# A change to a kernel

A Trainium2 kernel in raw Bass. Each change is traced through the code before it is run; then its result is given, and at the end why.

## The inputs

From the reference program:

~~~python
D_MODEL = 1024
BATCH = 1
SEQ = 512
DEPTH = 1
HEAD_DIM = 64
NSA_HEADS = 8
NSA_KV_HEADS = 2
NSA_REP = NSA_HEADS // NSA_KV_HEADS
CMP_LEN = 32
CMP_STRIDE = 16
CMP_HID = 256
SEL_LEN = 64
SEL_TOPN = 16
WINDOW = 512
SEL_FORCE = 1e4
MLA_HEADS = 8
Q_LORA = 256
KV_LORA = 128
QK_NOPE = 64
QK_ROPE = 32
V_DIM = 64
ROPE_THETA = 10000.0
N_BUCKETS = 32
MAX_DISTANCE = 2048
PEER_HEADS = 8
PEER_NKEYS = 128
PEER_EXPERTS = PEER_NKEYS * PEER_NKEYS
PEER_QDIM = 256
PEER_TOPK = 16
PEER_CHUNK = 128
Q_BLOCK = 128
EPS = 1e-6
NEG = -1e30
NSA_WIDTH = NSA_HEADS * HEAD_DIM
MLA_WIDTH = MLA_HEADS * V_DIM
KV_WIDTH = NSA_KV_HEADS * HEAD_DIM
IN_SIZES = (NSA_WIDTH,) + (KV_WIDTH,) * 6 + (3 * NSA_HEADS, Q_LORA, KV_LORA, QK_ROPE)
IN_TOTAL = NSA_WIDTH + 6 * KV_WIDTH + 3 * NSA_HEADS + Q_LORA + KV_LORA + QK_ROPE
kernel_name = "hymba_nsa_mla_peer_block"
_drawn_inputs = setup_inputs
def setup_inputs(seed: int = 0) -> dict:
    key = jax.random.key(seed)
    k = jax.random.split(key, 26)
    L = DEPTH
    def nrm(kk, shape, scale):
        return jax.random.normal(kk, shape, jnp.float32) * scale
    def gain(kk, shape):
        return 1.0 + 0.05 * jax.random.normal(kk, shape, jnp.float32)
    positions = (jnp.arange(SEQ, dtype=jnp.int32)[None, :]
                 + jax.random.randint(k[1], (BATCH, 1), 0, 4096, dtype=jnp.int32))
    return {
        "x": nrm(k[0], (BATCH, SEQ, D_MODEL), 1.0),
        "positions": positions,
        "norm1_g": gain(k[2], (L, D_MODEL)),
        "w_in": nrm(k[3], (L, D_MODEL, IN_TOTAL), D_MODEL ** -0.5),
        "cmp_pos": nrm(k[4], (L, CMP_LEN, HEAD_DIM), 0.1),
        "cmp_k_w1": nrm(k[5], (L, CMP_LEN * HEAD_DIM, CMP_HID), (CMP_LEN * HEAD_DIM) ** -0.5),
        "cmp_k_w2": nrm(k[6], (L, CMP_HID, HEAD_DIM), CMP_HID ** -0.5),
        "cmp_v_w1": nrm(k[7], (L, CMP_LEN * HEAD_DIM, CMP_HID), (CMP_LEN * HEAD_DIM) ** -0.5),
        "cmp_v_w2": nrm(k[8], (L, CMP_HID, HEAD_DIM), CMP_HID ** -0.5),
        "t5_bias": nrm(k[9], (N_BUCKETS, NSA_HEADS), 0.5),
        "q_norm_g": gain(k[10], (L, Q_LORA)),
        "w_q_up": nrm(k[11], (L, Q_LORA, MLA_HEADS * (QK_NOPE + QK_ROPE)), Q_LORA ** -0.5),
        "kv_norm_g": gain(k[12], (L, KV_LORA)),
        "w_kv_up": nrm(k[13], (L, KV_LORA, MLA_HEADS * (QK_NOPE + V_DIM)), KV_LORA ** -0.5),
        "grp_norm_nsa": gain(k[14], (L, NSA_WIDTH)),
        "grp_norm_mla": gain(k[15], (L, MLA_WIDTH)),
        "w_out": nrm(k[16], (L, NSA_WIDTH + MLA_WIDTH, D_MODEL), (NSA_WIDTH + MLA_WIDTH) ** -0.5),
        "norm2_g": gain(k[17], (L, D_MODEL)),
        "peer_wq": nrm(k[18], (L, D_MODEL, PEER_HEADS * PEER_QDIM), D_MODEL ** -0.5),
        "peer_keys1": nrm(k[19], (L, PEER_NKEYS, PEER_QDIM // 2), (PEER_QDIM // 2) ** -0.5),
        "peer_keys2": nrm(k[20], (L, PEER_NKEYS, PEER_QDIM // 2), (PEER_QDIM // 2) ** -0.5),
        "peer_u": nrm(k[21], (L, PEER_EXPERTS, D_MODEL), D_MODEL ** -0.5),
        "peer_v": nrm(k[22], (L, PEER_EXPERTS, D_MODEL), PEER_HEADS ** -0.5),
        "final_g": gain(k[23], (D_MODEL,)),
    }
def setup_inputs(seed=0):
    import zlib
    import numpy as np
    out = dict(_drawn_inputs(seed))
    spreads = {}
    factors = {}
    for name, (base, spread) in spreads.items():
        noise = np.random.default_rng([zlib.crc32(name.encode()), seed]).standard_normal(out[name].shape)
        drawn = base * np.exp(spread * noise) if base else spread * noise
        out[name] = jnp.asarray(drawn.astype(out[name].dtype))
    for name, factor in factors.items():
        out[name] = (out[name] * factor).astype(out[name].dtype)
    return out
~~~

## The kernel

This version passes the check below. Parts that the changes do not touch are left out, as marked.

~~~python
from contextlib import ExitStack
import numpy as np
import concourse.bass as bass
from concourse import mybir
F32 = mybir.dt.float32
F32R = mybir.dt.float32r
BF16 = mybir.dt.bfloat16
I32 = mybir.dt.int32
U32 = mybir.dt.uint32
ALU = mybir.AluOpType
ACT = mybir.ActivationFunctionType
X = mybir.AxisListType.X
P = 128
D = 1024
S = 512
QT = S // P
KD = D // P
DH = 64
HEADS = 8
GROUPS = 2
NSA_W = HEADS * DH
CMP_LEN, CMP_STRIDE, CMP_HID = 32, 16, 256
N_CMP = (S - CMP_LEN) // CMP_STRIDE + 1
# ... lines 24 to 30 left out
EPS = 1e-6
NEG = -1e30
BUCKETS = 32
R_CQ, R_CKV, R_VS, R_VW, R_KR, R_G = 0, 256, 384, 512, 640, 672
ROW_W = 696
C_KC, C_VC, C_KS, C_KW, C_Q = 0, 1, 2, 3, 4
# ... lines 37 to 50 left out
class Region:
    def __init__(self, nc, start, end):
        self.nc, self.at, self.end = nc, start, end
    def take(self, name, shape, dt=F32):
        size = int(np.prod(shape[1:])) * (2 if dt == BF16 else 4)
        tensor = self.nc.alloc_sbuf_tensor_at(name, shape, dt, offset=self.at)
        self.at += (size + 31) // 32 * 32
        assert self.at <= self.end, (name, self.at, self.end)
        return tensor
def project(nc, io, m, psum):
    with ExitStack() as ctx:
        sb = m.scratch().take
        def sem(name):
            return ctx.enter_context(nc.semaphore(name))
        xn = m.late().take("xn", [P, QT, D])
# ... lines 66 to 70 left out
        pairs = m.mla_values().take("pairs", [P, 2, GROUPS, S])
# ... lines 72 to 83 left out
        stat = sb("stat", [P, 4, 4])
        lat = sb("lat", [P, QT, 384])
        junk = sb("junk", [P, D])
# ... lines 87 to 99 left out
        neg_ok, eye_ok, ones_ok = sem("neg_ok"), sem("eye_ok"), sem("ones_ok")
        block = ctx.enter_context(nc.Block())
# ... lines 102 to 307 left out
def latents(nc, io, m, psum):
    with ExitStack() as ctx:
        sb = m.scratch().take
        def sem(name):
            return ctx.enter_context(nc.semaphore(name))
# ... lines 313 to 326 left out
        block = ctx.enter_context(nc.Block())
        @block.scalar
        def _(act):
            for t in range(QT):
                act.wait_ge(up_mm, t + 1)
                for b in range(2):
                    act.activation(qf[:, t, 4 * b:4 * b + 4, :].rearrange("p h d -> p (h d)"),
                                   psum[:, 4 * (t % 2) + b, 0:4 * QK], ACT.Copy).then_inc(upq_ok, 1)
            act.activation(m.gate[:, :, :], m.rows[:, :, R_G:ROW_W], ACT.Exp, scale=-1.0).then_inc(gate_e, 1)
            act.wait_ge(red_ok, 1)
            act.activation(trig[:, :, :, :].rearrange("p c t d -> p (c t d)"),
                           red[:, :, :].rearrange("p c n -> p (c n)"), ACT.Sin).then_inc(trig_ok, 1)
            for u in range(0, 2 * HEADS, 2):
                act.wait_ge(qkT_mm, u + 1)
                act.activation(m.qmT[:, u // 2, :], psum[0:QK, u % 8, :], ACT.Copy).then_inc(qkT_a, 1)
        @block.vector
        def _(dve):
            chain = [0]
            def link(ins):
                chain[0] += 1
                ins.then_inc(step, 1)
                dve.wait_ge(step, chain[0])
# ... lines 349 to 357 left out
            src = ang[:, :, :].rearrange("p t d -> p (t d)").unsqueeze(1).to_broadcast([P, 2, QT * HALF])
            for c in (TWO_PI_HI, TWO_PI_MID, TWO_PI_LO):
                link(dve.scalar_tensor_tensor(out=red[:, :, :], in0=turns[:, :, :], scalar=-c, in1=src,
                                              op0=ALU.mult, op1=ALU.add))
                src = red[:, :, :]
# ... lines 363 to 375 left out
            for n, (xx, tt) in enumerate(((k1, cos), (k2, sin), (k1, sin), (k2, cos))):
                dve.tensor_tensor(kpart[:, n], xx, tt, ALU.mult).then_inc(step, 1)
# ... lines 378 to 385 left out
            for t in range(QT):
# ... lines 387 to 389 left out
                for n, (xx, tt) in enumerate(((q1, cos_t), (q2, sin_t), (q1, sin_t), (q2, cos_t))):
                    dve.tensor_tensor(part[:, n, t], xx, tt, ALU.mult).then_inc(step, 1)
                    chain[0] += 1
            dve.wait_ge(step, chain[0])
            for t in range(QT):
                dve.tensor_tensor(qf[:, t, :, NOPE:NOPE + HALF], part[:, 0, t], part[:, 1, t], ALU.subtract
                                  ).then_inc(q_rot, 1)
                dve.tensor_tensor(qf[:, t, :, NOPE + HALF:QK], part[:, 2, t], part[:, 3, t], ALU.add).then_inc(q_rot, 1)
# ... lines 398 to 401 left out
        def _(pe):
# ... lines 403 to 416 left out
            pe.wait_ge(k_rot, QT)
            pe.wait_ge(q_rot, 2 * QT)
            for u in range(2 * HEADS):
                if u >= 8:
                    pe.wait_ge(qkT_a if u % 2 == 0 else qkT_v, (u - 8) // 2 + 1)
                for t in range(QT):
                    mm = pe.transpose(psum[0:QK, u % 8, t * P:(t + 1) * P], (qf if u % 2 == 0 else kf)[:, t, u // 2, :],
                                      m.eye[:, :])
                mm.then_inc(qkT_mm, 1)
def attend(nc, io, m, psum):
# ... lines 427 to 439 stand in the diff
            return ctx.enter_context(nc.semaphore(name))
# ... lines 441 to 468 stand in the diff
                i, b, h = units[u]
                if u >= S_N:
                    pe.wait_ge(s_in, u - S_N + 1)
                bank, q = psum[:, S_BANK + u % S_N, :], slice(i * P, (i + 1) * P)
                if b == 0:
                    r = slice(h * DH, (h + 1) * DH)
                    for n in range(4):
                        mm = pe.matmul(bank[:, n * N_CMP:(n + 1) * N_CMP], m.qT[r, n, q], m.kcT[r, :],
                                       start=True, stop=True)
                elif b < 3:
                    r = slice(h // 4 * DH, (h // 4 + 1) * DH)
                    mm = pe.matmul(bank[:, 0:(i + 1) * P], m.qT[r, h % 4, q], m.kT[r, b - 1, 0:(i + 1) * P],
                                   start=True, stop=True)
                else:
                    mm = pe.matmul(bank[:, 0:(i + 1) * P], m.qmT[:, h, q], m.kmT[:, h, 0:(i + 1) * P],
                                   start=True, stop=True)
# ... lines 485 to 491 stand in the diff
                    if b == 0:
# ... lines 493 to 523 stand in the diff
                if 2 <= s < n_units + 2:
                    turn(s - 2)
                if s >= 3:
# ... lines 527 to 533 stand in the diff
                    if s >= 3:
                        act.wait_ge(t_mm, s - 2)
                    if b == 0:
                        act.activation(pr[:, s % 3, 0:4 * N_CMP], sc[:, s % 3, 0:4 * N_CMP], ACT.Exp).then_inc(e_ok, 1)
# ... lines 538 to 546 stand in the diff
            def link(ins):
# ... lines 548 to 574 stand in the diff
                    if s >= 3:
                        dve.wait_ge(e_ok, s - 2)
                    bank, w = psum[:, S_BANK + s % S_N, :], (i + 1) * P
                    j0 = S - w
                    if b == 0:
                        out = sc[:, s % 3, 0:4 * N_CMP].rearrange("p (h n) -> p h n", h=4)
                        c0 = S - P + CMP_LEN - 1 - i * P
                        bias = m.bias[:, 4 * h:4 * h + 4, c0:c0 + (N_CMP - 1) * CMP_STRIDE + 1:CMP_STRIDE]
                        link(dve.tensor_tensor(out, bank[:, 0:4 * N_CMP].rearrange("p (h n) -> p h n", h=4), bias,
                                               ALU.add))
                        link(dve.tensor_reduce(top[:, s, :], out, X, ALU.max))
                        dve.tensor_tensor(out, out, top[:, s, :].unsqueeze(2).to_broadcast([P, 4, N_CMP]),
                                          ALU.subtract).then_inc(s_in, 1)
                    elif b < 3:
                        dve.tensor_tensor_reduce(sc[:, s % 3, 0:w], bank[:, 0:w], m.bias[:, h, j0:S], -1.0, 3.0e38,
                                                 ALU.add, ALU.min, top[:, s, 0:1]).then_inc(s_in, 1)
                    else:
                        dve.tensor_tensor_reduce(sc[:, s % 3, 0:w], bank[:, 0:w], m.mask[:, j0:S], -MLA_SCALE, 3.0e38,
# ... lines 593 to 722 stand in the diff
    for k in range(KD):
        for w, x in ((w_hi, x_hi), (w_hi, x_lo), (w_lo, x_hi)):
            mm = pe.matmul(bank, w[:, k, :], x[:, k, :], start=(i == 0), stop=(i == n - 1))
            i += 1
    return mm
def peer_scores(nc, io, m, psum):
    with ExitStack() as ctx:
        sb = m.scratch().take
        def sem(name):
            return ctx.enter_context(nc.semaphore(name))
        raw = sb("wq_raw", [P, 2, KD, P])
        hi = sb("wq_hi", [P, 2, KD, P], F32R)
        lo = sb("wq_lo", [P, 2, KD, P], F32R)
# ... lines 736 to 739 left out
        hi_ok, lo_ok, q_mm, q_ok, s_mm, s_ok = (
            sem("wqhi_ok"), sem("wqlo_ok"), sem("pq_mm"), sem("pq_ok"), sem("ps_mm"), sem("ps_ok"))
        block = ctx.enter_context(nc.Block())
        rounds = PH
        @block.sync
        def _(sp):
            sp.dma_start(keys[:, :, :], io.keysT).then_inc(keys_in, 16)
            for c in range(2):
                sp.dma_start(raw[:, c], io.wq[c]).then_inc(raw_in[c], 16)
            with sp.Fori(1, rounds) as h:
                for c in range(2):
                    sp.wait_ge(lo_ok, 2 * h - 1 + c)
                    sp.dma_start(raw[:, c], io.wq[bass.ds(2 * h + c, 1)].rearrange("o p k n -> p (o k) n")
                                 ).then_inc(raw_in[c], 16)
        @block.scalar
        def _(act):
            def split(h, c):
                act.wait_ge(raw_in[c], 16 * h + 16)
                act.activation(hi[:, c].rearrange("p k n -> p (k n)"), raw[:, c].rearrange("p k n -> p (k n)"),
                               ACT.Copy).then_inc(hi_ok, 1)
            split(0, 0)
            split(0, 1)
            def queries(h, c):
                act.wait_ge(q_mm, 2 * h + 1 + c)
                act.activation(qp[:, c, :], psum[:, c, :], ACT.Copy).then_inc(q_ok, 1)
# ... lines 765 to 771 left out
        def _(dve):
            def split(h, c):
                dve.wait_ge(hi_ok, 2 * h + 1 + c)
                dve.tensor_tensor(lo[:, c].rearrange("p k n -> p (k n)"), raw[:, c].rearrange("p k n -> p (k n)"),
                                  hi[:, c].rearrange("p k n -> p (k n)").bitcast(F32), ALU.subtract).then_inc(lo_ok, 1)
# ... lines 777 to 792 left out
        def _(pe):
# ... lines 794 to 818 left out
def experts(nc, io, m, psum):
    with ExitStack() as ctx:
        sb = m.scratch().take
        def sem(name):
            return ctx.enter_context(nc.semaphore(name))
        raw = sb("u_raw", [P, 2, KD, P])
        hi = sb("u_hi", [P, 2, KD, P], F32R)
        lo = sb("u_lo", [P, 2, KD, P], F32R)
# ... lines 827 to 829 left out
        hi_ok, lo_ok, a_mm, a_ok = sem("uhi_ok"), sem("ulo_ok"), sem("a_mm"), sem("a_ok")
# ... lines 831 to 833 left out
        hot_ok, is1_ok, w_mm, w_ok, w_out = sem("hot_ok"), sem("is1_ok"), sem("w_mm"), sem("w_ok"), [sem("w_out0"), sem("w_out1")]
        iota_ok = sem("iota_ok")
        block = ctx.enter_context(nc.Block())
# ... lines 837 to 845 left out
        def _(sp):
# ... lines 847 to 882 left out
        def _(pool):
            pool.iota(m.iota[:, :], pattern=[[1, P]], base=0, channel_multiplier=0,
                      allow_small_or_imprecise_dtypes=True).then_inc(iota_ok, 1)
            pool.iota(m.iota4[:, :, :], pattern=[[1, P], [0, QUAD]], base=0, channel_multiplier=0,
                      allow_small_or_imprecise_dtypes=True).then_inc(iota_ok, 1)
        @block.scalar
        def _(act):
            def split(r, c):
                act.wait_ge(raw_in[c], 16 * r + 16)
                act.activation(hi[:, c].rearrange("p k n -> p (k n)"), raw[:, c].rearrange("p k n -> p (k n)"),
                               ACT.Copy).then_inc(hi_ok, 1)
# ... lines 894 to 938 left out
        def _(dve):
            def split(r, c):
                dve.wait_ge(hi_ok, 2 * r + 1 + c)
                dve.tensor_tensor(lo[:, c].rearrange("p k n -> p (k n)"), raw[:, c].rearrange("p k n -> p (k n)"),
                                  hi[:, c].rearrange("p k n -> p (k n)").bitcast(F32), ALU.subtract).then_inc(lo_ok, 1)
            STEPS = 14
            low = -3.0e38
            def route(r):
                n = [0]
                def link(ins, before_max=False):
                    n[0] += 1
                    ins.then_inc(r_step, 1)
                    dve.wait_ge(r_step, r * STEPS + n[0])
                    if before_max:
                        dve.memset(m.pause[:, :], 0.0)
# ... lines 954 to 977 left out
                for c in range(2):
                    ins = dve.tensor_tensor(m.pick[:, c], m.rcf[:, c, :].unsqueeze(2).to_broadcast([P, TOPK, TOPK]),
                                            m.iota[:, 0:TOPK].unsqueeze(1).to_broadcast([P, TOPK, TOPK]), ALU.is_equal)
                link(ins)
                for c in range(2):
                    ins = dve.tensor_tensor(m.pick[:, c], m.pick[:, c],
# ... lines 984 to 1021 left out
            def hots(r, n, first=False):
# ... lines 1023 to 1031 left out
                for g in range(3):
                    ins = dve.tensor_tensor(m.hot1[:, n % 2, g], m.is1[:, n % 2], row(m.slot_gate[:, g]), ALU.mult)
# ... lines 1034 to 1083 left out
def combine(nc, io, m, psum):
    with ExitStack() as ctx:
        sb = m.scratch().take
        def sem(name):
            return ctx.enter_context(nc.semaphore(name))
        raw, x2, fg = m.v_raw, m.x2_back, m.final_gain
        hi = sb("v_hi", [P, 2, D], F32R)
        lo = sb("v_lo", [P, 2, D], F32R)
# ... lines 1092 to 1097 left out
        junk = early.take("fjunk", [P, D])
        stat = early.take("fstat", [P, 4, QT])
# ... lines 1100 to 1102 left out
        vhi_ok, vlo_ok, wa_ok, wahi_ok, walo_ok, o_mm = (
# ... lines 1104 to 1106 left out
        block = ctx.enter_context(nc.Block())
        @block.sync
        def _(sp):
# ... lines 1110 to 1135 left out
        def _(pool):
# ... lines 1137 to 1155 left out
        def _(act):
            def split(r, c, first=False):
                act.wait_ge(v_in[c], 16 * r + 16)
                if not first:
                    act.wait_ge(o_mm, 2 * r - 1 + c)
                act.activation(hi[:, c, :], raw[:, c, :], ACT.Copy).then_inc(vhi_ok, 1)
                act.wait_ge(wa_ok, 2 * r + 1 + c)
                act.activation(wa_hi[:, c, :], wa[:, c, :], ACT.Copy).then_inc(wahi_ok, 1)
# ... lines 1164 to 1176 left out
        def _(dve):
            def split(r, c, first=False):
                dve.wait_ge(ag_in[c], 32 * r + 32)
                if not first:
                    dve.wait_ge(walo_ok, 2 * r - 1 + c)
                    dve.wait_ge(wahi_ok, 2 * r - 1 + c)
                dve.tensor_tensor(wa[:, c, :], acts[:, c, :], gates[:, c, :], ALU.mult).then_inc(wa_ok, 1)
                dve.wait_ge(vhi_ok, 2 * r + 1 + c)
                dve.tensor_tensor(lo[:, c, :], raw[:, c, :], hi[:, c, :].bitcast(F32), ALU.subtract).then_inc(vlo_ok, 1)
                dve.wait_ge(wahi_ok, 2 * r + 1 + c)
                dve.tensor_tensor(wa_lo[:, c, :], wa[:, c, :], wa_hi[:, c, :].bitcast(F32), ALU.subtract
                                  ).then_inc(walo_ok, 1)
# ... lines 1189 to 1208 left out
        def _(pe):
            def tile(r, c, first=False, last=False):
                pe.wait_ge(vlo_ok, 2 * r + 1 + c)
                pe.wait_ge(walo_ok, 2 * r + 1 + c)
                for t in range(QT):
                    ts = slice(t * P, (t + 1) * P)
                    for b in range(2):
                        bs = slice(b * S, (b + 1) * S)
# ... lines 1217 to 1219 left out
                mm.then_inc(o_mm, 1)
# ... lines 1221 to 1227 left out
def hymba_peer_layer(nc, io, until=6):
    KB = 1024
    m = Memory()
    base = (nc.sbuf_base + 63) // 64 * 64
    end = nc.sbuf_usable_end
    shared = base + 1 * KB
    late = shared + 32 * KB
    rows = late + 16 * KB
    rest = rows + 16 * KB
    top = Region(nc, base, shared)
    m.eye = top.take("eye", [P, P])
    m.iota = top.take("iota", [P, P])
    m.early = lambda: Region(nc, shared, late)
    m.late = lambda: Region(nc, late, rows)
# ... lines 1242 to 1244 left out
    m.seen = kept.take("seen", [P, 1])
    m.bias = kept.take("bias", [P, HEADS, BIAS_W])
    m.rows = kept.take("rows", [P, QT, ROW_W])
# ... lines 1248 to 1250 left out
    m.vc = kept.take("vc", [N_CMP, GROUPS * DH])
    m.gate = kept.take("gate", [P, QT, 3 * HEADS])
    m.lstat = kept.take("lstat", [P, 3, 2 * QT])
    m.lsum = kept.take("lsum", [P, QT])
    m.inv = kept.take("inv", [P, HALF])
    m.pos = kept.take("pos", [P, QT], I32)
    values_at = kept.at
    m.mla_values = lambda: Region(nc, values_at, values_at + 8 * KB)
    m.vm = kept.take("vm", [P, QT, HEADS * DH])
    attend_free = kept.at
# ... lines 1261 to 1268 stand in the diff
            return m
        early = m.early()
# ... lines 1271 to 1285 stand in the diff
        m.dense = Region(nc, late, end).take("dense", [P, 2, NKEYS, CHUNK])
        after = late + 2 * NKEYS * CHUNK * 4
        before = Region(nc, late, after)
        m.ps = before.take("peer_s", [P, QT * PH * 2, NKEYS])
        m.cur = before.take("cur", [P, 2, NKEYS])
        m.cur2 = before.take("cur2", [P, 2, NKEYS])
        m.best = before.take("best", [P, 2, TOPK])
        m.where = before.take("where", [P, 2, TOPK], U32)
# ... lines 1294 to 1303 left out
        m.scratch = lambda: Region(nc, after, end)
# ... lines 1305 to 1321 left out
        m.v_in = [own.enter_context(nc.semaphore("v_in0")), own.enter_context(nc.semaphore("v_in1"))]
        m.x2_in = own.enter_context(nc.semaphore("x2_in"))
        m.scratch = lambda: Region(nc, slots.at, end)
# ... lines 1325 to 1327 left out
        m.scratch = lambda: Region(nc, ahead.at, late + NKEYS * CHUNK * 4)
# ... lines 1329 to 1338 left out
def layout(inputs):
# ... lines 1340 to 1347 left out
    q, kc, vc, ks, vs, kw, vw, gates, cq, ckv, kr = cuts
    q = q.reshape(D, GROUPS, HEADS // GROUPS, DH).transpose(0, 2, 1, 3).reshape(D, NSA_W)
    kv_up = a["w_kv_up"][0].reshape(KV_LORA, HEADS, 2, NOPE).transpose(0, 2, 1, 3).reshape(KV_LORA, -1)
    pairs = a["cmp_pos"][0].reshape(LP, P).T
# ... lines 1352 to 1368 left out
        "w_out": tiles(a["w_out"][0]),
# ... lines 1370 to 1376 left out
class Dram:
    def __init__(self, nc, arrays):
# ... lines 1379 to 1381 left out
        def scratch(name, shape):
# ... lines 1383 to 1398 left out
        self.grp_gain = given("grp_gain")
        self.w_out = given("w_out")
        self.g2 = given("g2")
# ... lines 1402 to 1408 left out
        self.x2 = scratch("x2", (S, D))
# ... lines 1410 to 1420 left out
~~~

## The check

Each version is built for the chip and then run in the instruction-level simulator with its race detector on. The run must end, and the outputs must be finite and agree with the reference within bounds. A version can fail by a data race, a semaphore race, a deadlock, NaN or inf, wrong values, a read of memory that it has not written, or a refusal by the build. The simulator fills memory that was never written with NaN and refuses most reads of bytes that still belong to an earlier tile. The race detector takes semaphore waits and drains, with what follows from them, as order. Queue order serves between TensorE's matmuls and transposes, except in the row-tile case below; on another engine it does not order a compute instruction's write after an earlier compute instruction's read, whatever the distance. It also counts as data races, when nothing orders them, two engines on one PSUM bank and 32-partition quadrant, reads included; two matmuls from different row tiles of one tiling mode into one bank and quadrant; and two Pool instructions in which different Q7 cores both read or both write the same 16 partitions, the cores being counted from each operand's start partition. A wait on an engine's compute instruction covers its earlier compute instructions. Most reads of SBUF or PSUM bytes last written under another tensor's name are refused, padding included.

## Change 1, to the kernel above

~~~diff
--- before.py
+++ after.py
@@ -427,13 +427,11 @@
     units = []
     for i in range(QT):
         units += [(i, 0, g) for g in range(GROUPS)]
-        units += [(i, b, (n % 2) * 4 + n // 2) for b in (1, 2) for n in range(HEADS)]
+        units += [(i, b, h) for h in range(HEADS) for b in (1, 2)]
         units += [(i, 3, h) for h in range(HEADS)]
-    last = {}
-    for u, (i, b, _) in enumerate(units):
-        last[(i, b)] = u
-    branches = [(i, b) for i in range(QT) for b in range(4)]
     n_units = len(units)
+    outs = [(i, c) for i in range(QT) for c in range(2)]
+    finish = [max(u for u, (ui, b, _) in enumerate(units) if ui == i and (b == 3) == (c == 1)) for i, c in outs]
     with ExitStack() as ctx:
         sb = m.scratch().take
         def sem(name):
@@ -441,28 +439,49 @@
         sc = sb("sc", [P, 3, S])
         pr = sb("pr", [P, 3, S])
         prT = sb("prT", [P, 3, S])
+        cprT = sb("cprT", [N_CMP, GROUPS, S])
         top = sb("top", [P, n_units, 4])
-        sums = sb("sums", [P, QT, 4, HEADS])
-        fac = sb("fac", [P, QT, 4, HEADS])
-        tmp = sb("tmp", [P, NSA_W])
-        s_mm, s_in, e_ok, c_step = sem("s_mm"), sem("s_in"), sem("e_ok"), sem("c_step")
-        t_mm, t_v, t_a, o_mm, o_in = sem("t_mm"), sem("t_v"), sem("t_a"), sem("o_mm"), sem("o_in")
+        sums = sb("sums", [P, n_units, 4])
+        fac = sb("fac", [P, n_units, 4])
+        scale = sb("scale", [P, 3, P])
+        og = sb("og", [P, 2, S])
+        sq = sb("sq", [P, 2, S])
+        sq2 = sb("sq2", [P, S // 2])
+        s_mm, s_in, e_ok, c_step, d_ok = sem("s_mm"), sem("s_in"), sem("e_ok"), sem("c_step"), sem("d_ok")
+        t_mm, t_v, t_a, v_mm = sem("t_mm"), sem("t_v"), sem("t_a"), sem("v_mm")
+        og_ok, sq_ok, half_ok, ssq_ok, ohi_ok, olo_ok = (
+            sem("og_ok"), sem("sq_ok"), sem("half_ok"), sem("ssq_ok"), sem("ohi_ok"), sem("olo_ok"))
+        seen_ok = sem("seen_ok")
         block = ctx.enter_context(nc.Block())
         S_BANK, T_BANK, O_BANK = 0, 3, 5
-        S_N, T_N, O_N = 3, 2, 2
+        S_N, T_N, O_N = 3, 2, 3
+        def valued(u):
+            return sum(b != 0 for _, b, _ in units[:u + 1])
         def copied(eng, u):
             eng.wait_ge(t_v if u % 2 == 0 else t_a, u // 2 + 1)
         def copy_out(eng, u):
-            i, b, _ = units[u]
+            i, b, g = units[u]
             eng.wait_ge(t_mm, u + 1)
-            if u >= 3:
-                eng.wait_ge(o_mm, u - 2)
-            rows, w = (N_CMP, S) if b == 0 else (P, (i + 1) * P)
-            src, dst = psum[0:rows, T_BANK + u % T_N, 0:w], prT[0:rows, u % 3, 0:w]
+            if b == 0:
+                rows, w, dst = N_CMP, S, cprT[:, g, :]
+                if i:
+                    eng.wait_ge(v_mm, valued(finish[2 * i - 2]))
+            else:
+                rows, w = P, (i + 1) * P
+                dst = prT[:, u % 3, 0:w]
+                if u >= 3 and units[u - 3][1]:
+                    eng.wait_ge(v_mm, valued(u - 3))
+            src = psum[0:rows, T_BANK + u % T_N, 0:w]
             if u % 2 == 0:
                 nc.vector.tensor_copy(dst, src).then_inc(t_v, 1)
             else:
                 nc.scalar.activation(dst, src, ACT.Copy).then_inc(t_a, 1)
+        @block.sync
+        def _(sp):
+            sp.dma_start(m.gain[:, 0, :], io.grp_gain).then_inc(m.gain_in, 16)
+            sp.dma_start(m.gain[:, 1, :], io.g2).then_inc(m.gain_in, 16)
+            for k in range(2):
+                sp.dma_start(m.wo_raw[:, k, :], io.w_out[:, k, :]).then_inc(m.wo_in[k], 16)
         @block.tensor
         def _(pe):
             def scores(u):
@@ -485,7 +504,7 @@
                 mm.then_inc(s_mm, 1)
             def turn(u):
                 i, b, _ = units[u]
-                pe.wait_ge(e_ok, u + 1)
+                pe.wait_ge(d_ok, u + 1)
                 if u >= T_N:
                     copied(pe, u - T_N)
                 for n in range(4 if b == 0 else i + 1):
@@ -493,31 +512,32 @@
                         mm = pe.transpose(psum[0:N_CMP, T_BANK + u % T_N, n * P:(n + 1) * P],
                                           pr[:, u % 3, n * N_CMP:(n + 1) * N_CMP], m.eye[:, :])
                     else:
-                        mm = pe.transpose(psum[:, T_BANK + u % T_N, n * P:(n + 1) * P],
-                                          pr[:, u % 3, n * P:(n + 1) * P], m.eye[:, :])
+                        mm = pe.matmul(psum[:, T_BANK + u % T_N, n * P:(n + 1) * P],
+                                       pr[:, u % 3, n * P:(n + 1) * P], scale[:, u % 3, :], start=True, stop=True)
                 mm.then_inc(t_mm, 1)
             def values(u):
                 i, b, h = units[u]
                 copied(pe, u)
-                bi = branches.index((i, b))
-                if bi >= O_N:
-                    pe.wait_ge(o_in, bi - O_N + 1)
-                bank = psum[:, O_BANK + bi % O_N, :]
                 if b == 0:
-                    for n in range(4):
-                        hh = h * 4 + n
-                        mm = pe.matmul(bank[:, hh * DH:(hh + 1) * DH], prT[0:N_CMP, u % 3, n * P:(n + 1) * P],
-                                       m.vc[:, h * DH:(h + 1) * DH], start=True, stop=True)
-                else:
-                    for n in range(i + 1):
-                        if b < 3:
-                            lo = (R_VS, R_VW)[b - 1] + h // 4 * DH
-                            v = m.rows[:, n, lo:lo + DH]
-                        else:
-                            v = m.vm[:, n, h * DH:(h + 1) * DH]
-                        mm = pe.matmul(bank[:, h * DH:(h + 1) * DH], prT[:, u % 3, n * P:(n + 1) * P], v,
-                                       start=(n == 0), stop=(n == i))
-                mm.then_inc(o_mm, 1)
+                    return
+                o = 2 * i + (b == 3)
+                if o >= O_N:
+                    pe.wait_ge(og_ok, o - O_N + 1)
+                    pe.wait_ge(sq_ok, o - O_N + 1)
+                out = psum[h % 2 * DH:(h % 2 + 1) * DH, O_BANK + o % O_N, h // 2 * P:(h // 2 + 1) * P]
+                if b == 1:
+                    g = h // 4
+                    pe.matmul(out, m.vc[:, g * DH:(g + 1) * DH], cprT[:, g, h % 4 * P:(h % 4 + 1) * P],
+                              start=True, stop=False)
+                for n in range(i + 1):
+                    if b < 3:
+                        lo = (R_VS, R_VW)[b - 1] + h // 4 * DH
+                        v = m.rows[:, n, lo:lo + DH]
+                    else:
+                        v = m.vm[:, n, h * DH:(h + 1) * DH]
+                    mm = pe.matmul(out, v, prT[:, u % 3, n * P:(n + 1) * P],
+                                   start=(b == 3 and n == 0), stop=(b != 1 and n == i))
+                mm.then_inc(v_mm, 1)
             for s in range(n_units + 3):
                 if s < n_units:
                     scores(s)
@@ -527,7 +547,7 @@
                     values(s - 3)
         @block.scalar
         def _(act):
-            for s in range(n_units + 3):
+            for s in range(n_units + 5):
                 if s < n_units:
                     i, b, h = units[s]
                     act.wait_ge(s_in, s + 1)
@@ -538,9 +558,35 @@
                     else:
                         w = (i + 1) * P
                         act.activation(pr[:, s % 3, 0:w], sc[:, s % 3, 0:w], ACT.Exp, bias=top[:, s, 0:1], scale=-1.0,
-                                       accum_out=sums[:, i, b, h:h + 1]).then_inc(e_ok, 1)
+                                       accum_out=sums[:, s, 0:1]).then_inc(e_ok, 1)
                 if s >= 2 and s % 2 == 1 and s - 2 < n_units:
                     copy_out(act, s - 2)
+                if s >= 4 and s - 4 in finish:
+                    o = finish.index(s - 4)
+                    act.wait_ge(v_mm, valued(s - 4))
+                    if o >= 2:
+                        act.wait_ge(half_ok, o - 1)
+                    act.activation(sq[:, o % 2, :], psum[:, O_BANK + o % O_N, :], ACT.Square).then_inc(sq_ok, 1)
+                if s >= 5 and s - 5 in finish:
+                    o = finish.index(s - 5)
+                    act.wait_ge(og_ok, o + 1)
+                    i, c = outs[o]
+                    act.activation(m.o_hi[:, 4 * c:4 * c + 4, i * P:(i + 1) * P],
+                                   og[:, o % 2, :].rearrange("p (k n) -> p k n", k=4), ACT.Copy).then_inc(ohi_ok, 1)
+        @block.gpsimd
+        def _(pool):
+            for o, (i, c) in enumerate(outs):
+                pool.wait_ge(sq_ok, o + 1)
+                if o:
+                    pool.wait_ge(ssq_ok, o)
+                pool.tensor_tensor(sq2[:, :], sq[:, o % 2, 0:S // 2], sq[:, o % 2, S // 2:S], ALU.add).then_inc(half_ok, 1)
+                pool.wait_ge(half_ok, o + 1)
+                pool.tensor_tensor(m.ssq[:, c, i * P:(i + 1) * P], sq2[:, 0:P], sq2[:, P:2 * P], ALU.add).then_inc(ssq_ok, 1)
+                pool.wait_ge(ohi_ok, o + 1)
+                pool.tensor_tensor(m.o_lo[:, 4 * c:4 * c + 4, i * P:(i + 1) * P],
+                                   og[:, o % 2, :].rearrange("p (k n) -> p k n", k=4),
+                                   m.o_hi[:, 4 * c:4 * c + 4, i * P:(i + 1) * P].bitcast(F32), ALU.subtract
+                                   ).then_inc(olo_ok, 1)
         @block.vector
         def _(dve):
             chain = [0]
@@ -548,27 +594,28 @@
                 chain[0] += 1
                 ins.then_inc(c_step, 1)
                 dve.wait_ge(c_step, chain[0])
-            def combine(bi):
-                i, b = branches[bi]
-                dve.wait_ge(e_ok, last[(i, b)] + 1)
-                f = fac[:, i, b, :]
-                link(dve.reciprocal(f, sums[:, i, b, :]))
-                if b < 3:
-                    link(dve.tensor_tensor(f, f, m.gate[:, i, :].rearrange("p (h b) -> p b h", b=3)[:, b, :], ALU.mult))
-                if b == 0 and i == 0:
-                    link(dve.tensor_scalar(f, f, m.seen[:, 0:1], None, ALU.mult))
-                dve.wait_ge(o_mm, last[(i, b)] + 1)
-                src = psum[:, O_BANK + bi % O_N, :].rearrange("p (h d) -> p h d", h=HEADS)
-                fb = f.unsqueeze(2).to_broadcast([P, HEADS, DH])
-                out = m.o[:, i, 1 if b == 3 else 0, :]
-                if b in (0, 3):
-                    dve.tensor_tensor(out.rearrange("p (h d) -> p h d", h=HEADS), src, fb, ALU.mult).then_inc(o_in, 1)
-                else:
-                    dve.tensor_tensor(tmp[:, :].rearrange("p (h d) -> p h d", h=HEADS), src, fb, ALU.mult
-                                      ).then_inc(o_in, 1)
-                    dve.wait_ge(o_in, bi + 1)
-                    link(dve.tensor_tensor(out, out, tmp[:, :], ALU.add))
-            for s in range(n_units + 4):
+            def factor(u):
+                i, b, h = units[u]
+                dve.wait_ge(e_ok, u + 1)
+                gate = m.gate[:, i, :].rearrange("p (h b) -> p b h", b=3)
+                if b == 0:
+                    p = pr[:, u % 3, 0:4 * N_CMP].rearrange("p (h n) -> p h n", h=4)
+                    link(dve.tensor_reduce(sums[:, u, :], p, X, ALU.add))
+                    link(dve.reciprocal(fac[:, u, :], sums[:, u, :]))
+                    link(dve.tensor_tensor(fac[:, u, :], fac[:, u, :], gate[:, 0, 4 * h:4 * h + 4], ALU.mult))
+                    dve.tensor_tensor(p, p, fac[:, u, :].unsqueeze(2).to_broadcast([P, 4, N_CMP]), ALU.mult
+                                      ).then_inc(d_ok, 1)
+                    return
+                link(dve.reciprocal(fac[:, u, 0:1], sums[:, u, 0:1]))
+                if u >= 3:
+                    dve.wait_ge(t_mm, u - 2)
+                dve.tensor_scalar(scale[:, u % 3, :], m.eye[:, :], fac[:, u, 0:1],
+                                  gate[:, b, h:h + 1] if b < 3 else None, ALU.mult, *([ALU.mult] if b < 3 else [])
+                                  ).then_inc(d_ok, 1)
+            gate0 = m.gate[:, 0, :].rearrange("p (h b) -> p b h", b=3)[:, 0, :]
+            dve.tensor_scalar(gate0, gate0, m.seen[:, 0:1], None, ALU.mult).then_inc(seen_ok, 1)
+            dve.wait_ge(seen_ok, 1)
+            for s in range(n_units + 5):
                 if s < n_units:
                     i, b, h = units[s]
                     dve.wait_ge(s_mm, s + 1)
@@ -593,130 +640,146 @@
                                                  ALU.add, ALU.min, top[:, s, 0:1]).then_inc(s_in, 1)
                 if s >= 2 and s % 2 == 0 and s - 2 < n_units:
                     copy_out(dve, s - 2)
-                if s >= 1 and s - 1 < n_units and units[s - 1][1] == 0:
-                    i, b, g = units[s - 1]
-                    dve.wait_ge(e_ok, s)
-                    link(dve.tensor_reduce(sums[:, i, 0, 4 * g:4 * g + 4],
-                                           pr[:, (s - 1) % 3, 0:4 * N_CMP].rearrange("p (h n) -> p h n", h=4),
-                                           X, ALU.add))
-                if s >= 4 and last[units[s - 4][0:2]] == s - 4:
-                    combine(branches.index(units[s - 4][0:2]))
+                if s >= 1 and s - 1 < n_units:
+                    factor(s - 1)
+                if s >= 4 and s - 4 in finish:
+                    o = finish.index(s - 4)
+                    i, c = outs[o]
+                    dve.wait_ge(v_mm, valued(s - 4))
+                    if o == 0:
+                        dve.wait_ge(m.gain_in, 32)
+                    if o >= 2:
+                        dve.wait_ge(olo_ok, o - 1)
+                    dve.tensor_tensor(og[:, o % 2, :].rearrange("p (k n) -> p k n", k=4),
+                                      psum[:, O_BANK + o % O_N, :].rearrange("p (k n) -> p k n", k=4),
+                                      m.gain[:, 0, 4 * c:4 * c + 4].unsqueeze(2).to_broadcast([P, 4, P]), ALU.mult
+                                      ).then_inc(og_ok, 1)
 def output(nc, io, m, psum):
     with ExitStack() as ctx:
         sb = m.scratch().take
         def sem(name):
             return ctx.enter_context(nc.semaphore(name))
-        w_out = sb("w_out", [P, KD, D])
-        oT = sb("oT", [P, KD, S])
-        h2T = sb("h2T", [P, KD, S])
-        gain = sb("gain", [P, 2, KD])
+        w_hi = sb("wo_hi", [P, KD, D], F32R)
+        w_lo = sb("wo_lo", [P, KD, D], F32R)
+        ones = sb("ones", [P, 1])
         stat = sb("ostat", [P, 4, 2 * QT])
         stat2 = sb("ostat2", [P, 4, QT])
-        junk = sb("ojunk", [P, 2, D])
-        xn = m.o
-        wo_in, gain_in = sem("wo_in"), sem("gain_in")
-        g_sq, g_var, g_std, g_rs, on_ok, oT_mm, oT_a, oT_v = (
-            sem("g_sq"), sem("g_var"), sem("g_std"), sem("g_rs"), sem("on_ok"), sem("oT_mm"), sem("oT_a"), sem("oT_v"))
+        scale = sb("oscale", [P, QT, P])
+        junk = sb("ojunk", [P, D])
+        wh_ok, wl_ok = sem("wh_ok"), sem("wl_ok")
+        ones_ok, g_mm, g_var, g_std, g_rs = sem("o_ones"), sem("g_mm"), sem("g_var"), sem("g_std"), sem("g_rs")
         y_mm, y_ok, x2_out = sem("y_mm"), sem("y_ok"), sem("x2_out")
-        y_sq, y_var, y_std, y_rs, yn_ok, yT_mm, h2_a, h2_v, hi_ok, lo_ok = (
-            sem("y_sq"), sem("y_var"), sem("y_std"), sem("y_rs"), sem("yn_ok"), sem("yT_mm"), sem("h2_a"), sem("h2_v"),
-            sem("hi_ok"), sem("lo_ok"))
+        y_sq, y_var, y_std, y_rs, y_dg, yT_mm, hi_ok, lo_ok = (
+            sem("y_sq"), sem("y_var"), sem("y_std"), sem("y_rs"), sem("y_dg"), sem("yT_mm"), sem("hi_ok"), sem("lo_ok"))
         block = ctx.enter_context(nc.Block())
+        banks = [(t, b) for t in range(QT) for b in range(2)]
         @block.sync
         def _(sp):
-            sp.dma_start(w_out[:, :, :], io.w_out).then_inc(wo_in, 16)
-            sp.dma_start(gain[:, 0, :], io.grp_gain).then_inc(gain_in, 16)
-            sp.dma_start(gain[:, 1, :], io.g2).then_inc(gain_in, 16)
-            sp.wait_ge(y_ok, 2 * QT)
-            sp.dma_start(io.x2.rearrange("(t p) d -> p t d", p=P), m.x[:, :, :]).then_inc(x2_out, 16)
-            sp.wait_ge(x2_out, 16)
+            for k in range(2, KD):
+                sp.wait_ge(wl_ok, k - 1)
+                sp.dma_start(m.wo_raw[:, k % 2, :], io.w_out[:, k, :]).then_inc(m.wo_in[k % 2], 16)
+            for t in range(QT):
+                sp.wait_ge(y_ok, 2 * QT + 2 * t + 2)
+                sp.dma_start(io.x2.rearrange("(t p) d -> t p d", p=P)[t], m.x[:, t, :]).then_inc(x2_out, 16)
+            sp.wait_ge(x2_out, 16 * QT)
+        @block.gpsimd
+        def _(pool):
+            pool.memset(ones[:, :], 1.0).then_inc(ones_ok, 1)
         @block.scalar
         def _(act):
-            for t in range(QT):
-                for b in range(2):
-                    if t + b:
-                        act.wait_ge(g_sq, 2 * t + b)
-                    act.activation(junk[:, 0, 0:NSA_W], m.o[:, t, b, :], ACT.Square,
-                                   accum_out=stat[:, 0, 2 * t + b:2 * t + b + 1]).then_inc(g_sq, 1)
+            def split(k):
+                act.wait_ge(m.wo_in[k % 2], 16 * (k // 2 + 1))
+                act.activation(w_hi[:, k, :], m.wo_raw[:, k % 2, :], ACT.Copy).then_inc(wh_ok, 1)
+            split(0)
+            split(1)
             act.wait_ge(g_var, 1)
             act.activation(stat[:, 2, :], stat[:, 1, :], ACT.Sqrt).then_inc(g_std, 1)
-            act.wait_ge(gain_in, 32)
-            act.wait_ge(oT_mm, 1)
-            for k in range(0, KD, 2):
-                act.activation(oT[:, k, :], psum[:, k, :], ACT.Copy, scale=gain[:, 0, k:k + 1]).then_inc(oT_a, 1)
-            for t in range(QT):
-                act.wait_ge(y_ok, 2 * t + 2)
+            for k in range(2, KD):
+                split(k)
+            for t in range(QT):
+                act.wait_ge(y_ok, 2 * QT + 2 * t + 2)
                 if t:
                     act.wait_ge(y_sq, t)
-                act.activation(junk[:, 1, :], m.x[:, t, :], ACT.Square, accum_out=stat2[:, 0, t:t + 1]).then_inc(y_sq, 1)
-            act.wait_ge(y_var, 1)
-            act.activation(stat2[:, 2, :], stat2[:, 1, :], ACT.Sqrt).then_inc(y_std, 1)
-            act.wait_ge(yT_mm, 1)
-            for k in range(0, KD, 2):
-                act.activation(h2T[:, k, :], psum[:, k, :], ACT.Copy, scale=gain[:, 1, k:k + 1]).then_inc(h2_a, 1)
+                act.activation(junk[:, :], m.x[:, t, :], ACT.Square, accum_out=stat2[:, 0, t:t + 1]).then_inc(y_sq, 1)
+                act.wait_ge(y_var, t + 1)
+                act.activation(stat2[:, 2, t:t + 1], stat2[:, 1, t:t + 1], ACT.Sqrt).then_inc(y_std, 1)
             for k in range(KD):
-                act.wait_ge(h2_a if k % 2 == 0 else h2_v, k // 2 + 1)
-                act.activation(m.h_hi[:, k, :], h2T[:, k, :], ACT.Copy).then_inc(hi_ok, 1)
+                act.wait_ge(yT_mm, k + 1)
+                act.activation(m.h_hi[:, k, :], psum[:, k, :], ACT.Copy, scale=m.gain[:, 1, k:k + 1]).then_inc(hi_ok, 1)
         @block.vector
         def _(dve):
-            dve.wait_ge(g_sq, 2 * QT)
-            dve.tensor_scalar(stat[:, 1, :], stat[:, 0, :], 1.0 / NSA_W, EPS, ALU.mult, ALU.add).then_inc(g_var, 1)
+            def split(k):
+                dve.wait_ge(wh_ok, k + 1)
+                dve.tensor_tensor(w_lo[:, k, :], m.wo_raw[:, k % 2, :], w_hi[:, k, :].bitcast(F32), ALU.subtract
+                                  ).then_inc(wl_ok, 1)
+            split(0)
+            dve.wait_ge(g_mm, 1)
+            dve.tensor_scalar(stat[:, 1, :], psum[:, 7, 0:2 * QT], 1.0 / NSA_W, EPS, ALU.mult, ALU.add).then_inc(g_var, 1)
+            split(1)
             dve.wait_ge(g_std, 1)
             dve.reciprocal(stat[:, 3, :], stat[:, 2, :]).then_inc(g_rs, 1)
+            for k in range(2, KD):
+                split(k)
             dve.wait_ge(g_rs, 1)
-            for t in range(QT):
-                for b in range(2):
-                    dve.tensor_scalar(m.o[:, t, b, :], m.o[:, t, b, :], stat[:, 3, 2 * t + b:2 * t + b + 1], None,
-                                      ALU.mult).then_inc(on_ok, 1)
-            dve.wait_ge(gain_in, 32)
-            dve.wait_ge(oT_mm, 1)
-            for k in range(1, KD, 2):
-                dve.tensor_scalar(oT[:, k, :], psum[:, k, :], gain[:, 0, k:k + 1], None, ALU.mult).then_inc(oT_v, 1)
-            for t in range(QT):
-                for b in range(2):
-                    dve.wait_ge(y_mm, 2 * t + b + 1)
+            for c in range(2):
+                for j, (t, b) in enumerate(banks):
+                    dve.wait_ge(y_mm, 2 * QT * c + j + 1)
+                    if c:
+                        dve.wait_ge(y_ok, j + 1)
                     xs = m.x[:, t, b * S:(b + 1) * S]
-                    dve.tensor_tensor(xs, psum[:, 2 * t + b, :], xs, ALU.add).then_inc(y_ok, 1)
-            dve.wait_ge(y_sq, QT)
-            dve.tensor_scalar(stat2[:, 1, :], stat2[:, 0, :], 1.0 / D, EPS, ALU.mult, ALU.add).then_inc(y_var, 1)
-            dve.wait_ge(y_std, 1)
-            dve.reciprocal(stat2[:, 3, :], stat2[:, 2, :]).then_inc(y_rs, 1)
-            dve.wait_ge(y_rs, 1)
-            for t in range(QT):
-                dve.tensor_scalar(xn[:, t, :, :].rearrange("p b n -> p (b n)"), m.x[:, t, :], stat2[:, 3, t:t + 1],
-                                  None, ALU.mult).then_inc(yn_ok, 1)
-            dve.wait_ge(yT_mm, 1)
-            for k in range(1, KD, 2):
-                dve.tensor_scalar(h2T[:, k, :], psum[:, k, :], gain[:, 1, k:k + 1], None, ALU.mult).then_inc(h2_v, 1)
+                    dve.scalar_tensor_tensor(out=xs, in0=psum[:, j, :], scalar=stat[:, 3, 2 * t + c:2 * t + c + 1],
+                                             in1=xs, op0=ALU.mult, op1=ALU.add).then_inc(y_ok, 1)
+                    if c and b:
+                        dve.wait_ge(y_sq, t + 1)
+                        dve.tensor_scalar(stat2[:, 1, t:t + 1], stat2[:, 0, t:t + 1], 1.0 / D, EPS, ALU.mult, ALU.add
+                                          ).then_inc(y_var, 1)
+                        dve.wait_ge(y_std, t + 1)
+                        dve.reciprocal(stat2[:, 3, t:t + 1], stat2[:, 2, t:t + 1]).then_inc(y_rs, 1)
+                        dve.wait_ge(y_rs, t + 1)
+                        dve.tensor_scalar(scale[:, t, :], m.eye[:, :], stat2[:, 3, t:t + 1], None, ALU.mult
+                                          ).then_inc(y_dg, 1)
             for k in range(KD):
                 dve.wait_ge(hi_ok, k + 1)
-                dve.wait_ge(h2_a if k % 2 == 0 else h2_v, k // 2 + 1)
-                dve.tensor_tensor(m.h_lo[:, k, :], h2T[:, k, :], m.h_hi[:, k, :].bitcast(F32), ALU.subtract
-                                  ).then_inc(lo_ok, 1)
+                dve.scalar_tensor_tensor(out=m.h_lo[:, k, :], in0=psum[:, k, :], scalar=m.gain[:, 1, k:k + 1],
+                                         in1=m.h_hi[:, k, :].bitcast(F32), op0=ALU.mult, op1=ALU.subtract
+                                         ).then_inc(lo_ok, 1)
         @block.tensor
         def _(pe):
-            for t in range(QT):
-                pe.wait_ge(on_ok, 2 * t + 2)
+            def product(j, k, start, stop):
+                t, b = banks[j]
+                ts, bs = slice(t * P, (t + 1) * P), slice(b * S, (b + 1) * S)
+                for n, (o, w) in enumerate(((m.o_hi, w_hi), (m.o_hi, w_lo), (m.o_lo, w_hi))):
+                    mm = pe.matmul(psum[:, j, :], o[:, k, ts], w[:, k, bs],
+                                   start=(start and n == 0), stop=(stop and n == 2), skip_group_check=True)
+                return mm
+            pe.wait_ge(ones_ok, 1)
+            for t in range(QT):
+                for c in range(2):
+                    mm = pe.matmul(psum[:, 7, 2 * t + c:2 * t + c + 1], m.ssq[:, c, t * P:(t + 1) * P], ones[:, :],
+                                   start=True, stop=True)
+            mm.then_inc(g_mm, 1)
+            for k in range(4):
+                pe.wait_ge(wl_ok, k + 1)
+                for j in range(len(banks)):
+                    if k == 0 and j == 7:
+                        pe.wait_ge(g_var, 1)
+                    mm = product(j, k, k == 0, k == 3)
+                    if k == 3:
+                        mm.then_inc(y_mm, 1)
+            pe.wait_ge(wl_ok, KD)
+            for j in range(len(banks)):
+                pe.wait_ge(y_ok, j + 1)
+                for k in range(4, KD):
+                    mm = product(j, k, k == 4, k == KD - 1)
+                mm.then_inc(y_mm, 1)
+            pe.wait_ge(y_ok, 4 * QT)
+            for t in range(QT):
+                pe.wait_ge(y_dg, t + 1)
                 for k in range(KD):
-                    mm = pe.transpose(psum[:, k, t * P:(t + 1) * P], m.o[:, t, k // 4, k % 4 * P:(k % 4 + 1) * P],
-                                      m.eye[:, :])
-            mm.then_inc(oT_mm, 1)
-            pe.wait_ge(oT_a, KD // 2)
-            pe.wait_ge(oT_v, KD // 2)
-            pe.wait_ge(wo_in, 16)
-            for t in range(QT):
-                for b in range(2):
-                    for k in range(KD):
-                        mm = pe.matmul(psum[:, 2 * t + b, :], oT[:, k, t * P:(t + 1) * P],
-                                       w_out[:, k, b * S:(b + 1) * S], start=(k == 0), stop=(k == KD - 1))
-                    mm.then_inc(y_mm, 1)
-            pe.wait_ge(y_ok, 2 * QT)
-            for t in range(QT):
-                pe.wait_ge(yn_ok, t + 1)
-                for k in range(KD):
-                    mm = pe.transpose(psum[:, k, t * P:(t + 1) * P], xn[:, t, k // 4, k % 4 * P:(k % 4 + 1) * P],
-                                      m.eye[:, :])
-            mm.then_inc(yT_mm, 1)
+                    mm = pe.matmul(psum[:, k, t * P:(t + 1) * P], m.x[:, t, k * P:(k + 1) * P], scale[:, t, :],
+                                   start=True, stop=True)
+                    if t == QT - 1:
+                        mm.then_inc(yT_mm, 1)
 def product3(pe, bank, w_hi, w_lo, x_hi, x_lo):
     n = 3 * KD
     i = 0
@@ -1261,8 +1324,16 @@
     m.wq_up = kept.take("wq_up", [P, 2, HEADS * QK])
     m.wkv_up = kept.take("wkv_up", [P, HEADS * (NOPE + DH)])
     m.latT = kept.take("latT", [P, 3, S])
+    tail = end // 32 * 32 - 29 * KB
+    last = Region(nc, tail, end)
+    m.o_lo = last.take("o_lo", [P, KD, S], F32R)
+    m.ssq = last.take("ssq", [P, 2, S])
+    m.wo_raw = last.take("wo_raw", [P, 2, D])
+    m.gain = last.take("gain", [P, 2, KD])
     with ExitStack() as own:
         psum = own.enter_context(nc.psum_tensor("psum", [P, 8, S], F32))
+        m.gain_in = own.enter_context(nc.semaphore("gain_in"))
+        m.wo_in = [own.enter_context(nc.semaphore("wo_in0")), own.enter_context(nc.semaphore("wo_in1"))]
         m.scratch = lambda: Region(nc, kept.at, end)
         project(nc, io, m, psum)
         if until < 2:
@@ -1271,15 +1342,15 @@
         m.qmT = early.take("qmT", [QK, HEADS, S])
         m.kmT = early.take("kmT", [QK, HEADS, S])
         latents(nc, io, m, psum)
-        m.scratch = lambda: Region(nc, attend_free, end)
-        m.o = m.late().take("o", [P, QT, 2, NSA_W])
+        m.scratch = lambda: Region(nc, attend_free, tail)
+        m.o_hi = m.late().take("o_hi", [P, KD, S], F32R)
         attend(nc, io, m, psum)
         if until < 3:
             return m
         parts = m.early()
         m.h_hi = parts.take("h_hi", [P, KD, S], F32R)
         m.h_lo = parts.take("h_lo", [P, KD, S], F32R)
-        m.scratch = lambda: Region(nc, rest, end)
+        m.scratch = lambda: Region(nc, rest, tail)
         output(nc, io, m, psum)
         if until < 4:
             return m
~~~

### Trace

1. Diff, hunk by hunk.
 - `units` now pairs branches 1 and 2 per head. `finish` replaces `last`, and `outs` holds eight (i, c) pairs.
 - Scratch adds `cprT`, `scale`, `og`, `sq`, `sq2` and grows `sums` and `fac`. Semaphores `d_ok`, `v_mm`, `og_ok`, `sq_ok`, `half_ok`, `ssq_ok`, `ohi_ok`, `olo_ok`, `seen_ok` are new, and `O_N` becomes 3 (banks 5 to 7).
 - `copy_out` sends branch 0 to `cprT` and the rest to `prT`. The sync queue loads `m.gain` and two slots of `m.wo_raw`.
 - `turn` uses a matmul against `scale` for branches 1 to 3. `values` writes transposed outputs into 64-partition halves.
 - Scalar gains a Square out of the O bank and a Copy to `m.o_hi`. GpSimd builds `sq2`, `m.ssq` and `m.o_lo`.
 - Vector gains `factor` and an `og` product out of the O bank.
 - `output` is rewritten around split weights, two accumulation passes and diagonal scaling. The layer function adds the `tail` region.

2. Unit indices. Each i has 2 + 16 + 8 = 26 units, so `n_units` = 104. `finish` is 17, 25, 43, 51, 69, 77, 95, 103. Both engine loops run to 108. For the last o, 7, Square and `og` fall at s = 107 and the `o_hi` copy at s = 108, so every output is drained.

3. Does the pipeline deadlock? At s = 2 Vector's `copy_out(dve, 0)` waits t_mm ≥ 1. `turn(0)` waits `d_ok` ≥ 1, which `factor(0)` gives at Vector iteration 1 after e_ok ≥ 1. A middle trip, s = 30: `copy_out(28)` is branch 0 of i = 1 and waits `valued(finish[0])` = 16. That is `values(17)`, which the tensor queue issues at iteration 20, well before `turn(28)` at iteration 30. No circular wait shows up.

4. Do the accumulating groups disturb each other? For head h, `if b == 1:` starts with `start=True, stop=False`, then the selected and window products follow with `start` false. Units (i,1,h) and (i,2,h) are adjacent, so a group completes before the next head of that partition half starts. Heads 0 and 1 use partitions 0–63 and 64–127. The Trainium skill's PSUM page says a starting matmul clears bits over the bank and the quadrants written, not data, so head 2's start leaves head 0's finished sum intact. Branch 3 starts at n = 0. The sums hold.

5. Orientation. `turn` computes `pr.T @ diag`, giving [keys, queries] with each query column scaled. `values` with `v` stationary [128, 64] gives [64, 128]: partition h%2·64 + d, column block h//2. Feature h·64 + d therefore sits at k = h//2, matching `w_out` tiles and `m.o_hi[:, 4 * c:4 * c + 4, ...]`. `m.vc` and `cprT` both span N_CMP = 31 partitions. Operands are legal.

6. O bank reuse by the tensor queue. For o = 3 it needs o = 0 read by both readers: `pe.wait_ge(og_ok, o - O_N + 1)` and `pe.wait_ge(sq_ok, o - O_N + 1)` ask for 1 and 1. That separates the tensor writes from both readers.

7. The two readers of one O bank: are they separated from each other? Scalar does, at s − 4 in `finish`, `act.wait_ge(v_mm, valued(s - 4))`, then `act.activation(sq[:, o % 2, :], psum[:, O_BANK + o % O_N, :], ACT.Square).then_inc(sq_ok, 1)`. Vector, at the same s, does `dve.wait_ge(v_mm, valued(s - 4))`, then the `og` product with `psum[:, O_BANK + o % O_N, :]` as input and `.then_inc(og_ok, 1)`.
 For o = 0, s = 21, both read bank 5 on all 128 partitions after v_mm ≥ 16.

8. Search for an indirect order at o = 0.
 Square first? Vector before `og` waits s_mm ≥ 22, e_ok ≥ 19, then in `factor(20)` e_ok ≥ 21 and t_mm ≥ 18, then v_mm ≥ 16 and gain_in ≥ 32. Scalar's Square follows exp 21, whose e_ok is 22. None of Vector's waits reaches past that, and none names `sq_ok`.
 `og` first? Scalar before Square waits s_in ≥ 22, t_mm ≥ 19, t_mm ≥ 20 in `copy_out(19)`, and v_mm ≥ 16. The s_in of unit 21 is issued by Vector ahead of `og`. t_mm 20 rests on d_ok 20, which comes from `factor(19)` at Vector iteration 20. Neither includes `og`. `act.wait_ge(og_ok, o + 1)` stands one iteration later, after Square.
 So nothing orders the pair.

9. Later trips. For o = 2, Scalar adds half_ok ≥ 1 and Vector adds olo_ok ≥ 1, both about o = 0. For o = 7, s = 107, no scores remain; half_ok ≥ 6 and olo_ok ≥ 6 concern o = 5. The pair is unordered every time. The Trainium skill's PSUM page says VectorE and ScalarE on one bank and quadrant at once collide even when both only read, and the stated check counts that as a data race.

10. GpSimd buffers. `sq2` rewrite for o waits ssq_ok ≥ o, `sq` reuse waits half_ok, and `og` reuse waits olo_ok, which itself follows ohi_ok. All operands are SBUF and start at partition 0, so each Q7 core keeps its own partitions. Closed.

11. `factor` reuse. `scale[:, u % 3]` waits t_mm ≥ u − 2, meaning `turn(u-3)` has read it. `pr` in place for branch 0 goes through linked steps and ends in `d_ok`. Closed.

12. Tail and scratch. The tail holds 16384 + 4096 + 8192 + 64 = 28736 bytes of 29696. Attend's scratch is about 38 KiB; its start lies behind left-out lines, so no total is formed. `wo_raw` and `gain` are loaded under their own names before reads that wait `m.wo_in` and `gain_in`.

13. `output` banks. Bank 7 statistics are read by Vector before `g_var`, and the tensor queue waits `g_var` at k = 0, j = 7. The second pass waits y_ok ≥ j + 1. At the end Scalar reads bank k for `h_hi`, and Vector's read of bank k waits `hi_ok` ≥ k + 1, so there the two readers are ordered, in contrast with step 7.

14. Weighing. The only finding is the Square on Scalar and the `og` product on Vector reading one O bank, with no chain of waits in either direction, from o = 0 in unit iteration 21. It precedes everything in `output` and needs no special data. The forecast is a PSUM bank conflict reported as a data race. The remaining doubt is whether the detector's condition needs actual overlap in time, though both are released by the same `v_mm` count.

Verdict before the run: it fails with a data race (chance of passing: 7 in 100).

### Result

The version failed with a data race.

~~~text
PsumBankConflict: PSUM bank conflict (core 0): Activation READ(psum) and the earlier DVE READ(psum) both use PSUM bank 5, partitions 0-31, and nothing orders them: the earlier instruction is DVE instruction #205 and engine Activation is only synchronized with DVE instructions through #202.
Prior Instruction I-2852 : DVE TensorTensor wait:S[gain_in]>=32 out=[dt.float32@og_874_set:[[1024, 128], [1, 512]]] in=[dt.float32@psum_set+2560:[[4096, 128], [1, 512]], dt.float32@gain_72_set:[[16, 128], [1, 4], [0, 128]]] op=AluOpType.mult  update:S[og_ok]++1
Current Instruction I-2175 : ACT Activation wait:S[v_mm]>=16 out=[dt.float32@sq_875_set:[[1024, 128], [1, 512]]] in=[dt.float32@psum_set+2560:[[4096, 128], [1, 512]], 0, 1, 0] func=ActivationFunctionType.Square  update:S[sq_ok]++1
~~~

## Trying a fix

Steps 7 and 8 found this fault. The Activation READ is the Square waiting v_mm >= 16; the earlier DVE READ, #205, is the `og` product on bank 5. Activation is synchronized only through DVE #202. Vector needs `sq_ok` of the same o before `og`.

~~~diff
--- before.py
+++ after.py
@@ -651,4 +651,5 @@
                     if o >= 2:
                         dve.wait_ge(olo_ok, o - 1)
+                    dve.wait_ge(sq_ok, o + 1)
                     dve.tensor_tensor(og[:, o % 2, :].rearrange("p (k n) -> p k n", k=4),
                                       psum[:, O_BANK + o % O_N, :].rearrange("p (k n) -> p k n", k=4),
~~~

The wait puts each Square before the `og` product of the same o. Square at iteration s needs s_in s + 1, which Vector gives earlier in that iteration, t_mm and v_mm from work already released, and half_ok about o - 2, so no circle closes, at s = 107 either. The tensor queue already waits for both readers. No buffer grows. The remaining risk is a later fault in `output` or in values, which the first stop hid. Chance of passing: 87 in 100.

The patched version passed the check.

The run confirms that the one added wait orders the two readers and closes no circle of waits. The patch cures the fault; it was not run on a chip. It gives up the overlap of each Square with the `og` product of the same o, which one bank and quadrant does not allow, and keeps the rest of the change. The forecast's "Square at iteration s needs s_in s + 1" does not hold at s = 107, where no such wait stands.

## Why change 1 failed

The rule is in the stated check and in the Trainium skill's PSUM page: two engines on one bank and quadrant conflict, reads included. Before the change the O banks had one reader, Vector in `combine`, so no wait between readers was needed.

A chip would be harmed where the two reads overlap in time (not run): the skill page measured ScalarE against VectorE reads as `PSUM_COLLISION`, with colliding readers mostly getting wrong data.

The trace in hindsight. The forecast before the first run was right, and steps 7 and 8 decided it.

Step 3 is false in "`copy_out(28)` is branch 0 of i = 1": branch 0 of i = 1 is units 26 and 27, and unit 28 is branch 1. The wait on 16 belongs to `copy_out(26)` at s = 28 and to `copy_out(27)` at s = 29; `copy_out(28)` waits `valued(25)` = 24. The patched version, which has one wait more, passed, so these waits end in no deadlock with or without the patch.

Step 14's doubt is settled: the message asks only for order, saying "nothing orders them". Step 12 left attend's total open because its start is behind left-out lines; the build got past it. Its "about 38 KiB" counts to 38272 bytes, which is 37.4 KiB.

To carry over. When a change gives a PSUM bank and quadrant a second reader on another engine, look for a wait, or a chain of waits, that orders the two readers; a shared wait on the producing matmul orders neither before the other, and on trn2 Scalar and Vector reads of one bank and quadrant collide when they overlap in time.
